# A change to a kernel

A Trainium2 kernel in Tile. Each change is traced through the code before it is run; then its result is given, and at the end why.

## The inputs

From the reference program:

~~~python
D_MODEL = 1024
BATCH = 1
SEQ = 256
DEPTH = 2
N_MIXERS = 2
N_A_LAYERS = (DEPTH + 1) // 2
N_B_LAYERS = DEPTH // 2
HGRN_EXPAND = 128
HGRN_HEADS = D_MODEL // HGRN_EXPAND
HGRN_FDIM = HGRN_HEADS * HGRN_EXPAND
HGRN_IDIM = D_MODEL // HGRN_HEADS
HGRN_CHUNK = 64
ATTN_HEADS = 8
ATTN_HEAD_DIM = D_MODEL // ATTN_HEADS
MOBA_BLOCK = 256
MOBA_TOPK = 3
MOBA_QCHUNK = 32
REL_BUCKETS = 32
REL_MAX_DISTANCE = 1024
D_FF = -(-(8 * D_MODEL) // (3 * 256)) * 256
RMS_EPS = 1e-6
kernel_name = "hgrn2_moba_interleaved_hybrid"
_drawn_inputs = setup_inputs
def setup_inputs(seed: int = 0) -> dict:
    key = jax.random.key(seed)
    ks = jax.random.split(key, 14)
    nrm = lambda k, shape, fan_in: jax.random.normal(k, shape, jnp.float32) * (fan_in ** -0.5)
    gain = lambda k, shape: 1.0 + 0.02 * jax.random.normal(k, shape, jnp.float32)
    return {
        "x": jax.random.normal(ks[0], (BATCH, SEQ, D_MODEL), jnp.float32),
        "norm_mix": gain(ks[1], (DEPTH, D_MODEL)),
        "norm_ffn": gain(ks[2], (DEPTH, D_MODEL)),
        "hgrn_w_in": nrm(ks[3], (N_A_LAYERS, D_MODEL, 2 * HGRN_FDIM + 2 * D_MODEL), D_MODEL),
        "hgrn_lb_logits": 1.0 + 0.1 * jax.random.normal(ks[4], (N_A_LAYERS + 1, HGRN_FDIM), jnp.float32),
        "hgrn_out_norm": gain(ks[5], (N_A_LAYERS, D_MODEL)),
        "hgrn_w_out": nrm(ks[6], (N_A_LAYERS, D_MODEL, D_MODEL), D_MODEL),
        "moba_w_in": nrm(ks[7], (N_B_LAYERS, D_MODEL, 3 * D_MODEL), D_MODEL),
        "moba_w_out": nrm(ks[8], (N_B_LAYERS, D_MODEL, D_MODEL), D_MODEL),
        "rel_bias_table": 0.5 * jax.random.normal(ks[9], (REL_BUCKETS, ATTN_HEADS), jnp.float32),
        "ffn_w13": nrm(ks[10], (DEPTH, D_MODEL, 2 * D_FF), D_MODEL),
        "ffn_w2": nrm(ks[11], (DEPTH, D_FF, D_MODEL), D_FF),
        "final_norm": gain(ks[12], (D_MODEL,)),
    }
def setup_inputs(seed=0):
    import zlib
    import numpy as np
    out = dict(_drawn_inputs(seed))
    spreads = {}
    factors = {'norm_mix': 3.82,
     'norm_ffn': 2.915,
     'hgrn_lb_logits': 6.041,
     'hgrn_out_norm': 4.554,
     'final_norm': 2.883}
    for name, (base, spread) in spreads.items():
        noise = np.random.default_rng([zlib.crc32(name.encode()), seed]).standard_normal(out[name].shape)
        drawn = base * np.exp(spread * noise) if base else spread * noise
        out[name] = __import__('jax').numpy.asarray(drawn.astype(out[name].dtype))
    for name, factor in factors.items():
        out[name] = (out[name] * factor).astype(out[name].dtype)
    return out
~~~

## The kernel

This version passes the check below. Parts that the changes do not touch are left out, as marked.

~~~python
from contextlib import ExitStack
import concourse.bass as bass
import concourse.tile as tile
from concourse import mybir
from concourse._compat import with_exitstack
from concourse.masks import make_identity
FT = mybir.dt.float32
FR = mybir.dt.float32r
I32 = mybir.dt.int32
U8 = mybir.dt.uint8
AF = mybir.ActivationFunctionType
OP = mybir.AluOpType
P = 128
S = 256
D = 1024
DFF = 2816
NH = 8
KT = D // P
FTN = DFF // P
EPS = 1e-6
SCALE = float(P) ** -0.5
MASKED = -1.0e30
MAGIC = 0x5F3759DF
CHUNK = 1024
# ... lines 25 to 31 stand in the diff
def quad(layer, k):
    return [("ffn_w2", layer, k + a, 512 * b, 512) for a, b in ((0, 1), (1, 0), (1, 1), (0, 0))]
def weight_plan():
    plan = []
    def token_major(name, c0):
# ... lines 37 to 42 left out
    def column(name, layer, c0, ks=range(KT)):
        for k in ks:
            plan.append((name, layer, k, c0, P))
# ... lines 46 to 55 left out
    def ffn(layer):
# ... lines 57 to 63 left out
        for j in range(4, FTN):
            column("ffn_w13", layer, P * j)
            column("ffn_w13", layer, DFF + P * j)
            if (j % 2 and 4 < j < FTN - 1) or j == FTN - 2:
                plan.extend(quad(layer, j - 5 + j // (FTN - 2)))
        last = [(k, nh) for k in range(FTN - 4, FTN) for nh in range(2)]
        for k, nh in last if layer else sorted(last, key=lambda p: p[::-1]):
            plan.append(("ffn_w2", layer, k, 512 * nh, 512))
    token_major("hgrn_w_in", 2 * D)
# ... lines 73 to 79 stand in the diff
    for h in range(NH):
        column("moba_w_in", 0, P * h)
        column("moba_w_in", 0, D + P * h)
    all_rows("moba_w_out")
    ffn(1)
# ... lines 85 to 88 left out
class Buf:
    def __init__(self, ring):
        self.ring, self.tile, self.readers, self.writers, self.held = ring, None, [], [], False
    def __getitem__(self, i):
        return self.tile[i]
class Ring:
    def __init__(self, make, bufs):
        self.make, self.bufs, self.past = make, bufs, []
    def new(self, held=False):
# ... lines 98 to 103 stand in the diff
    def new(self, held=False):
        b = Buf(self)
        b.held = held
        return b
    def first(self, order):
        best = None
        for s in self.slots:
            t = None if not s[2] else 0.0 if s[1] is None else order.done(s[1])
            if t is not None and (best is None or t < best[0]):
                best = t, s
        return best
# ... lines 115 to 119 left out
class Order:
# ... lines 121 to 123 left out
    def __init__(self):
        self.clock = {"V": 0.0, "A": 0.0, "G": 0.0, "S": 0.0}
        self.now = 0.0
        self.tile = 0.0
        self.dma = 0.0
        self.wait = {"V": [], "A": [], "G": [], "S": [], "T": []}
        self.seq = 0
    def op(self, eng, cost, fn, reads=(), writes=(), alloc=(), due=0.0, nbytes=0, early=None):
        o = Op()
        o.early = self.EARLY if early is None else early
        o.after, o.lag = None, 0.0
        o.eng, o.cost, o.fn, o.alloc, o.nbytes = eng, cost, fn, tuple(alloc), nbytes
        o.due, o.end, o.seq = self.tile + due, None, self.seq
        self.seq += 1
        deps = []
        for b in reads:
            deps += b.writers
        for b in writes:
            deps += b.readers
        o.deps = [d for d in dict.fromkeys(deps)]
        for b in reads:
            b.readers.append(o)
        for b in tuple(writes) + o.alloc:
            b.writers.append(o)
        self.wait[eng].append(o)
        return o
# ... lines 150 to 222 left out
    def need(self, cond):
        for _ in range(20000):
# ... lines 225 to 235 left out
        raise RuntimeError([(o.eng, o.due, o.fn) for w in self.wait.values() for o in w][:20])
# ... lines 237 to 251 left out
    def flush(self):
        while any(self.wait.values()):
            self.pump()
            self.now += 25.0
def cv(n, fast=False):
    return ((n / 2 if fast else n) + 66) / 0.96
def ca(n, ptr=0):
    return n / 1.2 + 93 + 93 * ptr
def cg(n):
    return 150 + 2.1 * n
def ct(n):
    return 4 * max(n, P) / 2.4 + 3
MM = 109.2
@with_exitstack
def hybrid_trunk(ctx: ExitStack, tc: tile.TileContext, wts, xT, par, gfin, tab, onehot, masks, out):
    nc = tc.nc
    V, A, G, T = nc.vector, nc.scalar, nc.gpsimd, nc.tensor
    ctx.enter_context(tc.manual_schedule())
    sb = ctx.enter_context(tc.tile_pool(name="sb", bufs=1))
    ps = ctx.enter_context(tc.tile_pool(name="ps", bufs=4, space=bass.MemoryType.PSUM))
    dr = ctx.enter_context(tc.tile_pool(name="dr", bufs=1, space=bass.MemoryType.DRAM))
    od = Order()
    rings = {}
    def cut(b, off, *dims):
        t = b.tile if hasattr(b, "ring") else b
        return bass.AP(tensor=t.tensor, offset=t.offset + off, ap=[list(t.ap[0])] + [list(d) for d in dims])
    def ring(tag, shape, bufs, dt=FT):
        if tag not in rings:
            rings[tag] = Ring(lambda: sb.tile(shape, dt, name=tag, tag=tag, bufs=bufs), bufs)
        return rings[tag]
    def new(tag, shape, bufs=1, dt=FT, held=False):
        return ring(tag, shape, bufs, dt).new(held)
    def alias(tag, other, shape, dt=FT):
        o = rings[other]
        rings[tag] = Ring(lambda: sb.tile(shape, dt, name=tag, tag=other, bufs=o.bufs), o.bufs)
        rings[tag].past = o.past
    def lay_out():
        sb.tile([P, 96], FT, name="lead")
        for t in ("whi", "wlo"):
            ring(t, [P, SUB], NSUB, FR).make()
        sb.tile([P, 48], FT, name="gap")
# ... lines 293 to 301 stand in the diff
        return b
    for g in "AB":
        rings["ps" + g] = Ring(lambda g=g: ps.tile([P, 512], FT, name="ps" + g, tag=g, bufs=4), 4)
    def bank(g, held=False):
        return rings["ps" + g].new(held)
# ... lines 307 to 313 left out
    class Mark:
        def __init__(self, end):
            self.end = end
    def wrote(b):
        b.writers = [Mark(od.now)]
    plan = weight_plan()
    RAW, NSUB = 6, 6
    lay_out()
    rings["raw"] = Slots([sb.tile([P, SUB], FT, name=f"raw{i}") for i in range(RAW)])
# ... lines 323 to 334 left out
    subs, at, then = [], 0, []
# ... lines 336 to 339 left out
    for si, (_, n) in enumerate(segs):
# ... lines 341 to 357 left out
    def make_subs(upto):
        while ws["made"] < min(upto, len(subs)):
# ... lines 360 to 366 left out
            src = {"": raws, "D": diffs, "S": raws, "T": sums}[kind][si]
# ... lines 368 to 372 left out
                ws["A"] = od.op("V", cv(n, True), lambda h=h, r=src, n=n: V.tensor_copy(h[:, :n], r[:, :n]), reads=[src], alloc=[h],
                      due=due - 10)
# ... lines 375 to 377 left out
            ov = od.op("V", cv(n), lambda h=h, lo=lo, r=src, o=o, n=n: V.tensor_tensor(
                lo[:, :n], r[:, o:o + n], h[:, :n].bitcast(FT), op=OP.subtract), reads=[src, h], alloc=[lo], due=due + .01)
# ... lines 380 to 392 left out
    diffs, sums, splits = {}, {}, []
# ... lines 394 to 399 left out
        od.op("V", cv(512), lambda: V.tensor_tensor(d.tile, a[:, :512], a[:, 512:], op=OP.subtract), reads=[a], alloc=[d],
              due=due - 1)
# ... lines 402 to 404 left out
        od.op("V", cv(SUB), lambda: V.tensor_tensor(halves(t.tile), halves(a.tile), cut(b, 512, (-512, 2), (1, 512)),
                                                    op=OP.add), reads=[a, b], alloc=[t],
              due=due - 8 if quads[si] == FTN - 6 else due + 1)
        if quads[si] == FTN - 6:
            od.op("V", cv(SUB), lambda: V.tensor_tensor(b.tile, a.tile, b.tile, op=OP.add), reads=[a], writes=[b],
                  due=due - 7).deps.append(loads[si + 1])
            return
        c0 = segs[si][0]
        od.op("G", 1000, lambda: nc.gpsimd.dma_start(b.tile, wts[c0 // CHUNK], accum_op=OP.add), writes=[b],
              nbytes=2 * 524288, due=due + 1)
    class Piece:
        def __init__(self, i, c, n):
            self.i, self.c, self.n = i, c, n
# ... lines 418 to 447 left out
    def mm(o, a, b, start=False, stop=False):
        T.matmul(o, a, b, start=start, stop=stop, skip_group_check=True)
    class X:
        def __init__(self, tag, k, bufs=2):
            self.h = new(f"{tag}h{k}", [P, S], bufs, FR, held=True)
            self.l = new(f"{tag}l{k}", [P, S], bufs, FR, held=True)
# ... lines 454 to 461 left out
        def free(self):
            for b in (self.h, self.l):
                b.held = False
                b.readers.append(Mark(od.now))
    def mm_w(o, w, x, start=False, stop=False):
        mm(o, w.hi, x.hi, start=start)
# ... lines 468 to 470 left out
        mm(o, w.hi, x.lo, stop=stop)
        od.main(MM, 1)
        od.pump()
    def mm_x(o, x, w, tt, start=False, stop=False, cost=2 * MM, tiles=2.0):
# ... lines 475 to 488 left out
    ones = ones128[:, 0:1]
# ... lines 490 to 494 left out
    for _ in range(8):
# ... lines 496 to 498 left out
    od.now = 1000.0
    pv = fixed("pv", [P, 8, KT])
    class Issued:
        def __init__(self, si):
            self.si = si
# ... lines 504 to 507 left out
    od.op("S", 60, lambda: A.dma_start(pv.tile, par), writes=[pv], nbytes=32768, due=-100)
# ... lines 509 to 519 left out
    bt = new("bt", [P, NH * 3 * P])
    bt.tile = bt.ring.make()
    def inside(tag, c0, n, bufs, b=bt):
        turn = [0]
        def make():
            turn[0] += 1
            c = c0 + n * ((turn[0] - 1) % bufs)
# ... lines 527 to 537 stand in the diff
    oh = fixed("oh", [33, NOH])
    tb = fixed("tb", [33, NH])
    V.memset(tb[32:33, :], MASKED)
    for z in (od.op("S", 60, lambda: nc.sync.dma_start(oh.tile, onehot), writes=[oh], nbytes=60000, due=100),
              od.op("S", 60, lambda: nc.sync.dma_start(tb[:32, :], tab), writes=[tb], nbytes=4000, due=100)):
        z.deps.append(Issued(13))
# ... lines 544 to 546 left out
        od.op("A", ca(S, 1), lambda: A.activation(hi.tile, hT[:, k, :], AF.Copy, scale=gain(g)[:, k:k + 1]),
              reads=[h, pv], alloc=[hi], due=due)
        od.op("V", 396, lambda: V.scalar_tensor_tensor(lo.tile, hT[:, k, :], gain(g)[:, k:k + 1], hi.tile.bitcast(FT),
                                                       op0=OP.mult, op1=OP.subtract),
              reads=[h, pv, hi], alloc=[lo], due=due + .1)
    class Stats:
        def __init__(self):
            self.acc = None
        def add(self, fn, n, bs, due):
            if self.acc is None:
                self.acc = a = new("sqacc", [P, 512], 2)
                od.op("A", ca(n), lambda: A.activation(a[:, :n], fn(), AF.Square), reads=bs, alloc=[a], due=due)
            else:
                a = self.acc
                s = new("sq", [P, 512], 2)
# ... lines 562 to 591 stand in the diff
            c = bank(g)
            def spread():
                for tt in range(2):
                    T.transpose(c[:, tt * P:tt * P + P], y[:, tt:tt + 1].to_broadcast([P, P]), ident)
            od.op("T", 220, spread, reads=[y], alloc=[c], due=due, early=700.0)
            self.row = r = new("rrow", [P, S], 2)
            od.op("A", ca(S), lambda: A.activation(r.tile, c[:, :S], AF.Copy), reads=[c], alloc=[r], due=due - 40)
# ... lines 599 to 603 left out
            od.op("V", cv(512), lambda: V.tensor_tensor(t.tile, flat(), row.tile.unsqueeze(1).to_broadcast([P, 2, S]),
                                                        op=OP.mult), reads=[b, row], alloc=[t], due=due)
            od.op("V", cv(512), lambda: V.tensor_tensor(h2, t.tile, h2, op=OP.add), reads=[t], writes=hb[2 * i:2 * i + 2], due=due)
        else:
            od.op("V", cv(512), lambda: V.tensor_tensor(h2, flat(), h2, op=OP.add), reads=[b], writes=hb[2 * i:2 * i + 2], due=due)
# ... lines 609 to 624 left out
        for kk in ks:
# ... lines 626 to 653 left out
    def feature_major(name, layer, c0, x, g):
        b = main_bank(g)
        for k in range(KT):
            mm_w(b[:, :S], piece(name, layer, k, c0, P), x[k], start=(k == 0), stop=(k == KT - 1))
        wrote(b)
        b.held = False
        return b
    st0 = Stats()
    x0 = {k: X("x", k) for k in range(KT)}
    for k in range(KT):
        split_x(x0, k, 0, 8 * k - 5)
    for i in range(4):
# ... lines 666 to 672 stand in the diff
        od.op("V", 80, lambda i=i: V.tensor_tensor(le[:, i], gain(5 + i), lbm.tile, op=OP.subtract), reads=[lbm],
              writes=[le], due=50)
    od.op("A", 110, lambda: A.activation(le.tile, le.tile, AF.Exp), reads=[le], writes=[le], due=50)
    od.op("V", 80, lambda: V.tensor_tensor(lbm.tile, le[:, 0], le[:, 1], op=OP.add), reads=[le], writes=[lbm], due=60)
    od.op("V", 120, lambda: V.reciprocal(lbm.tile, lbm.tile), reads=[lbm], writes=[lbm], due=60)
    od.op("V", 80, lambda: V.tensor_tensor(lb.tile, le[:, 0], lbm.tile, op=OP.mult), reads=[le, lbm], writes=[lb], due=60)
    od.op("V", 80, lambda: V.tensor_scalar(oml.tile, lb.tile, -1.0, 1.0, op0=OP.mult, op1=OP.add), reads=[lb],
          writes=[oml], due=60)
    xs = {k: X("x", k) for k in range(KT)}
# ... lines 682 to 684 left out
        due = 72 + 1.5 * k
        od.op("V", 396, lambda: V.scalar_tensor_tensor(f.tile, hT[:, k, :], gain(0)[:, k:k + 1], st0.row.tile,
                                                       op0=OP.mult, op1=OP.mult), reads=[st0.row, hb[k]],
              alloc=[f], due=due)
        od.op("A", ca(S), lambda: A.activation(hi.tile, f.tile, AF.Copy), reads=[f], alloc=[hi], due=due)
        od.op("V", cv(S), lambda: V.tensor_tensor(lo.tile, f.tile, hi.tile.bitcast(FT), op=OP.subtract),
              reads=[f, hi], alloc=[lo], due=due)
    for k in range(KT):
        scaled_x(k)
    ii = new("ii", [P, 2, D])
    ii.tile = ii.ring.make()
    ii.ring.past.append(ii)
    def evac_i(nh, tt, b):
        od.op("A", ca(512, 1), lambda: A.activation(ii[:, tt, 512 * nh:512 * nh + 512], b[:, :], AF.Copy,
                                                    scale=st0.col[:, tt:tt + 1]),
# ... lines 700 to 705 left out
        od.op("G", 300, lambda t=t: G.memset(t.tile, 0.0), writes=[t], due=0)
    us = {}
    sto = Stats()
    def normed(h, b, due):
        if h:
            return b, lambda: b[:, :S]
        t = new("xsf", [P, S], 3)
# ... lines 713 to 724 stand in the diff
            b = bank("A", held=True)
            r = Ring(lambda: b.tile, 1)
            user = Buf(r)
            user.readers, user.writers = b.readers, b.writers
            r.past.append(user)
            scored[i] = b, r, user
            return b
        b, r, _ = scored[i]
# ... lines 733 to 748 stand in the diff
            b, src = normed(h, b, 6)
            sg = new("sgf", [P, S], 2)
# ... lines 751 to 757 stand in the diff
                  reads=[f], alloc=[k2], due=7)
            for m in (1, 2, 4, 8, 16, 32):
                a, t = self.tot[m], new(f"tot{2 * m}", [P, S // (2 * m)], 2)
                self.tot[2 * m] = t
                def prod(a=a, t=t):
                    v = a.tile.rearrange("p (b z) -> p b z", z=2)
                    G.tensor_tensor(t.tile, v[:, :, 0], v[:, :, 1], op=OP.mult)
                od.op("G", cg(S // (2 * m)), prod, reads=[a], alloc=[t], due=8)
        def query(self, b):
# ... lines 767 to 773 stand in the diff
            od.op("V", cv(S), lambda: V.tensor_tensor(plain(), par(src()), par(sg.tile), op=OP.mult),
                  reads=[b, sg], alloc=[mov], due=6)
            k1, ev = self.k1, self.even
            od.op("G", cg(P), lambda: G.tensor_tensor(
                ev[:, EVEN].rearrange("p (a t) -> p a t", a=2), cut(mov, P, (192, 2), (1, 64)),
# ... lines 779 to 900 stand in the diff
                  reads=[b3], writes=[pm], due=due)
            far = pm.writers[-1]
            def s0e():
                v = b0[:, :384].rearrange("p (a y x) -> p a y x", a=2, y=3)[:, :, 0:3:2]
                V.copy_predicated(pm[:, 0:3:2].rearrange("p a (x z) -> p a z x", z=2),
                                  mk[:, :2 * P].rearrange("p (a z x) -> p a z x", a=2, z=2), v)
            for n, fn in ((P, lambda: take(2, cut(b0, 64, (192, 2), (2, 32), (1, 2)))),
                          (P, lambda: take(4, cut(b, 0, (64, 2), (4, 16), (1, 4)))),
                          (P, lambda: take(8, cut(b, P, (64, 2), (8, 8), (1, 8)))), (S, s0e)):
                od.op("V", cv(n) + 170, fn, reads=[b0, b, mk], writes=[pm], due=due).deps.append(far)
            self.pm = pm
            if before:
                before.result()
# ... lines 914 to 965 stand in the diff
    banks = [main_bank("B") for _ in range(4)]
    for k in range(KT):
        out_rows("hgrn_w_out", 0, k, us, banks, KT, lambda i: residual(i, banks[i], x1, 2, st1, sto.row, 4 * i))
    st1.finish("B", 30)
    REP = 16
    scr = dr.tile([P, NOH], FT, name="scr")
# ... lines 972 to 977 left out
    od.op("A", ca(P), lambda: A.activation(heads(tbh.tile), many, AF.Copy), reads=[tb], alloc=[tbh], due=40)
    od.op("V", cv(P), lambda: V.tensor_tensor(heads(tbl.tile), many, heads(tbh.tile.bitcast(FT)), op=OP.subtract),
          reads=[tb, tbh], alloc=[tbl], due=40)
    od.op("A", ca(NOH), lambda: A.activation(ohr.tile, oh.tile, AF.Copy), reads=[oh], alloc=[ohr], due=40)
# ... lines 982 to 989 left out
    od.op("G", 1000, lambda: G.dma_start(scr, e.tile), reads=[e], writes=[scr_b], nbytes=4 * P * NOH, due=80)
# ... lines 991 to 997 left out
    at = [si for si, (c0, _) in enumerate(segs) if c0 >= c][0] + 26
    tables = [(r, 64, 1, rows(r, 1, 64)) for r in range(0, P, 64)]
    tables += [(r, REP, j, rows(off - r, NOH - 1, REP)) for r in range(0, P, REP) for j, off in ((0, 255), (2, 511))]
    for i, (r, n, j, src) in enumerate(tables):
# ... lines 1002 to 1032 left out
        for half in range(2):
# ... lines 1034 to 1042 left out
    class Strassen:
        def __init__(self, layer, x, stats, main, places, quadrants, turns, also=None):
# ... lines 1045 to 1049 left out
            od.op("V", 80, lambda: V.tensor_scalar(self.minus.tile, stats.col.tile, -1.0, None, op0=OP.mult),
                  reads=[stats.col], alloc=[self.minus], due=20)
# ... lines 1052 to 1086 left out
                od.op("A", ca(512), lambda b=b: A.activation(g.tile, b[:, :], AF.Copy), reads=[b], alloc=[g], due=0)
                b = g
            od.op("V", cv(S), lambda: V.tensor_tensor(s.tile, b[:, :S], row.tile, op=OP.mult),
                  reads=[b, row], alloc=[s], due=due)
            od.op("A", ca(S), lambda: A.activation(s.tile, s.tile, AF.Silu), reads=[s], writes=[s], due=due)
# ... lines 1092 to 1096 left out
                od.op("V", cv(S), lambda: V.tensor_tensor(u[:, c], b[:, S:], s.tile, op=OP.mult), reads=[b, s], due=due,
                      **(dict(writes=[u]) if j % 2 else dict(alloc=[u])))
# ... lines 1099 to 1163 left out
        def early(self, p):
# ... lines 1165 to 1208 left out
    def turned(i, nh):
        b = bank("B")
        def turn():
# ... lines 1212 to 1217 left out
    for nh, tt in ((0, 1), (0, 0), (1, 0), (1, 1)):
# ... lines 1219 to 1224 left out
        q, at = quadrants[tt, nh]
# ... lines 1226 to 1240 left out
    def evac_v(nh, tt, b):
        if tt == 0:
            for h in range(4 * nh, 4 * nh + 4):
# ... lines 1244 to 1247 left out
                o = od.op("V", cv(P) + 60, lambda w=w, c=c: V.scalar_tensor_tensor(
                    w[:, P:], b[:, c], st2.col[:, 0:1], w[:, :P].bitcast(FT), op0=OP.mult, op1=OP.subtract),
                    reads=[b, st2.col, w], writes=[w], due=4)
            return
        od.op("A", ca(512, 1), lambda: A.activation(vv[:, tt, 512 * nh:512 * nh + 512], b[:, :], AF.Copy,
                                                    scale=st2.col[:, tt:tt + 1]), reads=[b, st2.col], writes=[vv], due=4)
    token_major("moba_w_in", 2 * D, x2, "A", evac_v, 1, (("hi", "hi"), ("hi", "lo"), ("lo", "hi")))
# ... lines 1255 to 1261 stand in the diff
        od.op("V", cv(S), lambda: V.tensor_tensor(k.tile, kb[:, :S], st2.row.tile, op=OP.mult), reads=[kb, st2.row],
              alloc=[k], due=4)
        od.op("A", ca(S), lambda: A.activation(kh.tile, k.tile, AF.Copy), reads=[k], alloc=[kh], due=5)
        od.op("A", ca(P), lambda: A.activation(qs[:, :P], q[:, P:], AF.Copy), reads=[q], alloc=[qs], due=5)
        od.op("V", cv(P), lambda: V.tensor_tensor(qs[:, P:], q[:, P:], qs[:, :P].bitcast(FT), op=OP.subtract),
# ... lines 1267 to 1275 left out
        def scores():
            mm(b[:, P:384], qs[:, :P], kh.tile, start=True)
            mm(b[:, P:384], qs[:, P:], kh.tile)
            mm(b[:, P:384], qs[:, :P], kl.tile)
            mm(b[:, :P], q[:, :P], k[:, :P], stop=True)
# ... lines 1281 to 1304 left out
        b3 = bank("B")
        def values():
            w = vsplit[h]
            mm(b3[:, :S], w[:, :P], ph.tile, start=True)
            mm(b3[:, :S], w[:, P:], ph.tile)
            mm(b3[:, :S], w[:, :P], pl.tile)
            mm(b3[:, P:S], vv[:, 1, hs], pt(slice(0, P)), stop=True)
# ... lines 1312 to 1335 left out
    def flip_h(tt, half):
        b = bank("A")
        def turn():
# ... lines 1339 to 1349 left out
    FIN = ((1, 0, 256), (0, 0, 512), (1, 256, 256))
    class Final:
        def __init__(self, tt):
            self.tt = tt
            self.y = new("raw", [P, SUB], RAW)
            self.g = new("raw", [P, SUB], RAW)
            self.s = new("fs", [P, 3], 2)
# ... lines 1357 to 1464 left out
~~~

## The check

Each version is built for the chip and then run in the instruction-level simulator with its race detector on. The run must end, and the outputs must be finite and agree with the reference within bounds. A version can fail by a data race, a semaphore race, a deadlock, NaN or inf, wrong values, a read of memory that it has not written, or a refusal by the build. The simulator fills memory that was never written with NaN and refuses most reads of bytes that still belong to an earlier tile. Tile gives a tile its slot at its first write; tiles of one tag take their slots in the order in which the code first writes them, while other ready work may be reordered; a deadlock over slots is found when the kernel is built.

## Change 1, to the kernel above

~~~diff
--- before.py
+++ after.py
@@ -25,7 +25,6 @@
 SUB = 1024
 FIRST = (512, 512, 512, 512)
 LEVELS = (2, 4, 8, 16)
-JOINT = {4: 20, 8: 24, 16: 32, 32: 48, 64: 0}
 EVEN = slice(56, 56 + P)
 NOH = 640
 BUCKET_STARTS = tuple(range(17)) + (21, 27, 35, 46, 59, 77, 99, 128, 166, 216)
@@ -73,7 +72,9 @@
     for h in range(NH):
         column("hgrn_w_in", 0, D + P * h)
         column("hgrn_w_in", 0, P * h)
-        column("hgrn_w_in", 0, 3 * D + P * h)
+        if h:
+            column("hgrn_w_in", 0, 3 * D + P * h - P)
+    column("hgrn_w_in", 0, 4 * D - P)
     all_rows("hgrn_w_out")
     ffn(0)
     token_major("moba_w_in", 2 * D)
@@ -98,6 +99,14 @@
         b = Buf(self)
         b.held = held
         return b
+class Past(list):
+    def __init__(self, base):
+        self.base = base
+    def __len__(self):
+        return list.__len__(self) + len(self.base)
+    def __getitem__(self, i):
+        n = list.__len__(self)
+        return list.__getitem__(self, i) if -i <= n else self.base[i + n]
 class Slots:
     def __init__(self, tiles):
         self.slots = [[t, None, True] for t in tiles]
@@ -293,9 +302,11 @@
         for k in range(KT):
             for part in "hl":
                 ring(f"x{part}{k}", [P, S], 2, FR).make()
-        for m in (1, 2, 4, 8, 16, 32, 64):
+        for m in (1, 2):
             for part in "qk":
                 ring(f"{part}{m}", [P, S], 2).make()
+        for m in (4, 8, 16, 32, 64):
+            ring(f"kq{m}", [P, 512], 2).make()
     def fixed(tag, shape, dt=FT):
         b = new(tag, shape, 1, dt)
         b.tile = b.ring.make()
@@ -527,11 +538,14 @@
             return b.tile[:, c:c + n]
         rings[tag] = Ring(make, bufs)
         return c0 + n * bufs
-    at = inside("so", 0, S, 3)
-    at = inside("xsf", at, S, 3)
-    at = inside("q128", at + 24, P, 2)
-    at = inside("k128", at + 32, P, 2)
+    inside("so", 0, S, 6)
+    at = inside("xsf", 3 * S, S, 3)
+    at = inside("cross", at + 56, P, 2)
     pm_at = at + 40
+    at = pm_at + 6 * P
+    for m in (4, 8, 16, 32, 64):
+        at = inside(f"tot{m}", at, S // m, 2)
+    small_at = at
     mk = fixed("mk", [P, NMK], U8)
     o = od.op("S", 60, lambda: nc.sync.dma_start(mk.tile, masks), writes=[mk], nbytes=NMK * P, due=65)
     o.deps.append(Issued(11))
@@ -562,30 +576,31 @@
                 od.op("A", ca(n), lambda: A.activation(s[:, :n], fn(), AF.Square), reads=bs, alloc=[s], due=due)
                 od.op("V", cv(n), lambda: V.tensor_tensor(a[:, :n], a[:, :n], s[:, :n], op=OP.add),
                       reads=[s, a], writes=[a], due=due)
-        def add_half(self, i, fn, bs, due):
-            c = slice(i % 2 * S, i % 2 * S + S)
-            if i % 2 == 0:
-                self.part = new(*(("sqacc", [P, 512], 2) if self.acc is None else ("sq", [P, 512], 2)))
-            s = self.part
-            od.op("A", ca(S), lambda: A.activation(s[:, c], fn(), AF.Square), reads=bs if i % 2 == 0 else [*bs, s],
-                  due=due, **(dict(alloc=[s]) if i % 2 == 0 else dict(writes=[s])))
-            if i % 2 and self.acc is None:
-                self.acc = s
-            elif i % 2:
-                a = self.acc
-                od.op("V", cv(512), lambda: V.tensor_tensor(a.tile, a.tile, s.tile, op=OP.add), reads=[s, a], writes=[a],
-                      due=due)
         def finish(self, g, due, pow_cost=500):
             a = self.acc
             b = bank(g)
             od.op("V", cv(S), lambda: V.tensor_tensor(a[:, :S], a[:, :S], a[:, S:], op=OP.add), reads=[a], writes=[a],
                   due=due)
+            self.sums(a, b, due)
+            self.root(b, 0, g, due, pow_cost)
+        def sums(self, a, b, due):
             def sums():
                 for tt in range(2):
                     mm(b[:, tt:tt + 1], a[:, tt * P:tt * P + P], ones, start=(tt == 0), stop=True)
             od.op("T", 430, sums, reads=[a], alloc=[b], due=due, early=700.0)
+        def root(self, b, at, g, due, pow_cost=500):
             v = new("nv", [P, 2], 2)
-            od.op("V", 80, lambda: V.tensor_scalar(v.tile, b[:, :2], 1.0 / D, EPS, op0=OP.mult, op1=OP.add),
+            src = lambda: b[:, :2]
+            if at:
+                t, src = new("sq", [P, 512], 2), lambda: t[:, :2]
+                od.op("A", ca(2 * NH), lambda b=b: A.activation(t[:, :2 * NH], b[:, at:at + 2 * NH], AF.Copy), reads=[b], alloc=[t],
+                      due=due - 40)
+                def total():
+                    for n in (NH, NH // 2, NH // 4):
+                        V.tensor_tensor(t[:, :n], t[:, :n], t[:, n:2 * n], op=OP.add)
+                od.op("V", 400, total, reads=[t], writes=[t], due=due - 40)
+                b = t
+            od.op("V", 80, lambda: V.tensor_scalar(v.tile, src(), 1.0 / D, EPS, op0=OP.mult, op1=OP.add),
                   reads=[b], alloc=[v], due=due - 40)
             self.col = y = new("ny", [P, 2], 4)
             od.op("G", pow_cost, lambda: G.tensor_tensor(y.tile, v.tile, mhalf, op=OP.pow), reads=[v], alloc=[y], due=due)
@@ -666,7 +681,11 @@
         st0.add(lambda i=i: hT[:, 2 * i:2 * i + 2, :].rearrange("p j t -> p (j t)"), 512,
                 [*hb[2 * i:2 * i + 2], x0[2 * i].h], 16 + 8 * i)
     st0.finish("A", 15)
-    lbm, le, lb, oml = (fixed(n, [P, KT]) if n != "le" else fixed(n, [P, 2, KT]) for n in ("lbm", "le", "lb", "oml"))
+    lbm, le, lb, oml = (Buf(None) for _ in range(4))
+    for i, t in enumerate((lbm, lb, oml)):
+        t.tile = bt.tile[:, small_at + KT * i:small_at + KT * i + KT]
+    le.tile = bt.tile[:, small_at + 3 * KT:small_at + 5 * KT].rearrange("p (i k) -> p i k", i=2)
+    assert small_at + 5 * KT <= NH * 3 * P, small_at
     od.op("V", 80, lambda: V.tensor_tensor(lbm.tile, gain(5), gain(6), op=OP.max),
           reads=[pv, x0[3].l], writes=[lbm], due=50)
     for i in range(2):
@@ -713,12 +732,15 @@
         od.op("V", cv(S), lambda: V.tensor_tensor(t.tile, b[:, :S], st0.row.tile, op=OP.mult), reads=[b, st0.row],
               alloc=[t], due=due)
         return t, lambda: t.tile
-    turn = [rings["k16"].make() for _ in range(2)]
-    def alternate():
-        turn.append(turn.pop(0))
-        return turn[1]
-    rings["k16"].make = alternate
-    zeroed = od.op("G", 1400, lambda: [G.memset(t, 0.0) for t in turn], due=0)
+    def two(ring, of=lambda t: t):
+        turn = [of(ring.make()) for _ in range(2)]
+        def alternate():
+            turn.append(turn.pop(0))
+            return turn[1]
+        ring.make = alternate
+        return turn
+    zeros = list(two(rings["q1"]))
+    zeroed = od.op("G", 1400, lambda: [G.memset(t, 0.0) for t in zeros], due=0)
     scored = {}
     def score_bank(h, i):
         if h == 0:
@@ -733,16 +755,17 @@
         u = r.new()
         scored[i] = b, r, u
         return u
+    def part(o, keys, moving, g, start=True, stop=True):
+        T.matmul(o, keys[:, 32 * g:32 * g + 32], moving, start=start, stop=stop, skip_group_check=True,
+                 tile_position=(0, 32 * g))
     class Core:
         def __init__(self, h, before):
             self.h, self.before = h, before
             self.f = new("ff", [P, S], 2)
-            self.so = new("so", [P, S], 3)
-            self.Q = {m: new(f"q{m}", [P, S], 2) for m in (4, 8, 16, 32, 64)}
-            self.even = new("q2", [P, S], 2)
-            self.k1 = new("k1", [P, S], 2)
-            self.K = {m: new(f"k{m}", [P, S], 2) for m in (2, 4, 8, 16, 32)}
-            self.K[64], self.kk = new("k128", [P, P], 2), new("k64", [P, S], 2)
+            self.so = new("so", [P, S], 6)
+            self.KQ = {m: new(f"kq{m}", [P, 512], 2) for m in (4, 8, 16, 32, 64)}
+            self.even, self.k1, self.k2 = new("q2", [P, S], 2), new("k1", [P, S], 2), new("k2", [P, S], 2)
+            self.kz, self.cross = new("q1", [P, S], 2), new("cross", [P, P], 2)
             self.tot = {1: self.f}
         def forget(self, b):
             h, f = self.h, self.f
@@ -751,7 +774,7 @@
             od.op("A", ca(S), lambda: A.activation(sg.tile, src(), AF.Sigmoid), reads=[b], alloc=[sg], due=6)
             od.op("A", ca(S, 2), lambda: A.activation(f.tile, sg.tile, AF.Identity, scale=oml[:, h:h + 1],
                                                       bias=lb[:, h:h + 1]), reads=[sg, oml, lb], alloc=[f], due=6)
-            k1, k2 = self.k1, self.K[2]
+            k1, k2 = self.k1, self.k2
             od.op("A", ca(P), lambda: A.activation(k1[:, :P].rearrange("p (a t) -> p a t", a=2), first(f, 1), AF.Identity,
                                                    scale=-1.0, bias=1.0), reads=[f], alloc=[k1], due=7)
             od.op("A", ca(P), lambda: A.activation(second(k2, 1), second(f, 1), AF.Identity, scale=-1.0, bias=1.0),
@@ -767,7 +790,7 @@
             f = self.f
             b, src = normed(self.h, b, 6)
             sg = new("sgq", [P, S], 3)
-            self.mov = mov = new("mov", [P, 512], 2)
+            self.mov = mov = new("mov", [P, 512], 4)
             plain = lambda: mov[:, P:384].rearrange("p (a z t) -> p a z t", a=2, z=2)
             par = lambda t: t.rearrange("p (a t z) -> p a z t", a=2, z=2)
             od.op("A", ca(S), lambda: A.activation(sg.tile, src(), AF.Sigmoid), reads=[b], alloc=[sg], due=6)
@@ -779,122 +802,113 @@
                 k1[:, :P].rearrange("p (a t) -> p a t", a=2), op=OP.mult), reads=[mov, k1], alloc=[ev], due=8)
             for n, m in enumerate((1, 2, 4, 8, 16, 32, 64)):
                 self.step(m, 9 + 3 * n)
-            self.scores(30)
         def gate(self, b):
             so = self.so
-            b, src = normed(self.h, b, 12)
-            od.op("A", ca(S), lambda: A.activation(so.tile, src(), AF.Sigmoid), reads=[b], alloc=[so], due=12)
+            od.op("A", ca(S), lambda: A.activation(so.tile, b[:, :S], AF.Sigmoid), reads=[b], alloc=[so], due=12)
         def step(self, m, due):
-            Q, K, tot = self.Q, self.K, self.tot[m]
-            if m < 64:
-                k, kn = self.k1 if m == 1 else K[2], K[2]
-                n = P // m
-                bc = lambda z: cut(tot, z, (n + 1 - 2 * z, 2), (2, n // 2), (0, m))
-                if m == 1:
-                    q, pair = self.mov, self.tot[2]
-                    od.op("V", cv(P), lambda: V.tensor_tensor(
-                        cut(q, 0, (385, 2), (64, 2), (2, 32)), cut(q, P, (192, 2), (1, 2), (2, 32)),
-                        cut(tot, 0, (P + 1, 2), (2, 2), (4, 32)), op=OP.mult), reads=[q, tot], writes=[q], due=due)
-                    od.op("V", cv(P), lambda: V.tensor_tensor(
-                        cut(q, 1, (383, 2), (64, 2), (2, 32)), cut(q, 192, (64, 2), (1, 2), (2, 32)),
-                        cut(pair, 0, (64, 2), (1, 2), (2, 32)), op=OP.mult), reads=[q, pair], writes=[q], due=due)
-                    od.op("V", cv(P), lambda: V.tensor_tensor(
-                        first(kn, 1), k[:, :P].rearrange("p (a t) -> p a t", a=2), second(tot, 1), op=OP.mult),
-                        reads=[k, tot], writes=[kn], due=due).deps.append(kn.writers[0])
-                    return
-                elif m == 2:
-                    q, qn = self.mov, Q[4]
-                    of = lambda z: cut(q, 64 * z, (448 - P * z, 2), (2, 32), (1, 2))
-                else:
-                    q, qn = Q[m], Q[2 * m]
-                    of = lambda z: (first, second)[z](q, m)
-                od.op("V", cv(P), lambda: V.tensor_tensor(second(qn, m), of(1), bc(0), op=OP.mult), reads=[q, tot],
-                      alloc=[qn], due=due)
-                o = od.op("A", ca(P), lambda: A.activation(first(qn, m), of(0), AF.Copy), reads=[q], writes=[qn],
-                          due=due + .1)
-                o.deps.append(qn.writers[0])
-                kk, kn = self.kk, K[2 * m]
-                if m == 2:
-                    od.op("V", cv(P), lambda: V.tensor_tensor(first(kk, m), first(k, m), bc(1), op=OP.mult),
-                          reads=[k, tot], alloc=[kk], due=due)
-                    o = od.op("A", ca(P), lambda: A.activation(second(kk, m), second(k, m), AF.Copy), reads=[k],
-                              writes=[kk], due=due + .1)
-                    o.deps.append(kk.writers[0])
-                else:
-                    od.op("V", cv(P), lambda: V.tensor_tensor(first(kk, m), first(kk, m), bc(1), op=OP.mult),
-                          reads=[kk, tot], writes=[kk], due=due)
+            tot, k2 = self.tot[m], self.k2
+            n = P // m
+            if m == 1:
+                q, pair, k = self.mov, self.tot[2], self.k1
+                od.op("V", cv(P), lambda: V.tensor_tensor(
+                    cut(q, 0, (385, 2), (64, 2), (2, 32)), cut(q, P, (192, 2), (1, 2), (2, 32)),
+                    cut(tot, 0, (P + 1, 2), (2, 2), (4, 32)), op=OP.mult), reads=[q, tot], writes=[q], due=due)
+                od.op("V", cv(P), lambda: V.tensor_tensor(
+                    cut(q, 1, (383, 2), (64, 2), (2, 32)), cut(q, 192, (64, 2), (1, 2), (2, 32)),
+                    cut(pair, 0, (64, 2), (1, 2), (2, 32)), op=OP.mult), reads=[q, pair], writes=[q], due=due)
+                od.op("V", cv(P), lambda: V.tensor_tensor(
+                    first(k2, 1), k[:, :P].rearrange("p (a t) -> p a t", a=2), second(tot, 1), op=OP.mult),
+                    reads=[k, tot], writes=[k2], due=due).deps.append(k2.writers[0])
+            elif m == 2:
+                k, q, y, d = k2, self.mov, self.KQ[4], ((2 * m, 64 // m), (1, m))
+                o = od.op("V", cv(P), lambda: V.tensor_tensor(
+                    cut(y, 0, (384 + m, 2), *d), first(k, m), cut(tot, 1, (n - 1, 2), (2, n // 2), (0, m)), op=OP.mult),
+                    reads=[k, tot], alloc=[y], due=due)
+                od.op("V", cv(P), lambda: V.tensor_tensor(
+                    cut(y, S + m, (-P - m, 2), *d), cut(q, 64, (320, 2), (2, 32), (1, 2)),
+                    cut(tot, 0, (n + 1, 2), (2, n // 2), (0, m)), op=OP.mult), reads=[q, tot], writes=[y],
+                    due=due).after = o
+                od.op("A", ca(P), lambda: A.activation(cut(y, m, (384 - m, 2), *d), second(k, m), AF.Copy), reads=[k],
+                      writes=[y], due=due + .1).after = o
+                od.op("A", ca(P), lambda: A.activation(
+                    cut(y, S, (m - P, 2), *d), cut(q, 0, (448, 2), (2, 32), (1, 2)), AF.Copy), reads=[q], writes=[y],
+                    due=due + .1).after = o
+            elif m < 64:
+                x, y, d = self.KQ[m], self.KQ[2 * m], ((2 * m, P // m), (1, m))
+                o = od.op("V", cv(S), lambda: V.tensor_tensor(
+                    cut(y, 0, (S + m, 2), *d), cut(x, 0, (S + m, 2), *d), cut(tot, 1, (-1, 2), (2, n), (0, m)), op=OP.mult),
+                    reads=[x, tot], alloc=[y], due=due)
+                od.op("A", ca(S), lambda: A.activation(cut(y, m, (S - m, 2), *d), cut(x, m, (S - m, 2), *d), AF.Copy),
+                      reads=[x], writes=[y], due=due + .1).after = o
                 if m == 8:
-                    at = lambda t: cut(t, 0, (4 * m, 32 // m), (P + 2 * m, 2), (1, 2 * m))
-                    od.op("A", ca(P), lambda: A.activation(at(kn), at(kk), AF.Copy), reads=[kk], alloc=[kn],
-                          due=due + .2).deps.append(zeroed)
-                    return
-                od.op("A", ca(P), lambda: A.activation(
-                    joint(kn, 2 * m).rearrange("p (b z i) -> p b z i", z=2, i=2 * m),
-                    cut(kk, 0, (4 * m, 32 // m), (P + 2 * m, 2), (1, 2 * m)), AF.Copy), reads=[kk], alloc=[kn], due=due + .2)
-                return
-            self.q128 = q = new("q128", [P, P], 2)
-            Q, k = Q[64], self.kk
-            def last():
-                A.activation(q[:, :64], Q[:, P:192], AF.Copy, scale=tot[:, 3:4])
-                A.activation(q[:, 64:], Q[:, 192:], AF.Copy)
-                A.activation(k[:, :64], k[:, :64], AF.Copy, scale=tot[:, 1:2])
-            od.op("A", 3 * ca(64) + 186, last, reads=[Q, k, tot], writes=[k], alloc=[q], due=due)
+                    kz, e = self.kz, (1, 16)
+                    od.op("A", ca(P), lambda: A.activation(cut(kz, 0, (32, 4), (P + 16, 2), e), cut(y, 0, (32, 4), (400, 2), e),
+                                                           AF.Copy), reads=[y], alloc=[kz], due=due + .2).deps.append(zeroed)
+            else:
+                x, c = self.KQ[64], self.cross
+                od.op("V", cv(P), lambda: V.tensor_tensor(
+                    c.tile.rearrange("p (a t) -> p a t", a=2), cut(x, 0, (P, 2), (1, 64)), cut(tot, 1, (2, 2), (0, 64)),
+                    op=OP.mult), reads=[x, tot], alloc=[c], due=due)
         def scores(self, due):
-            h, Q, K, mov = self.h, self.Q, self.K, self.mov
+            h, KQ, k2, mov = self.h, self.KQ, self.k2, self.mov
             pm = pms[h % 2]
             moff = {2: 2 * P, 4: 3 * P, 8: 4 * P}
             def take(m, src):
                 d = ((2 * m, 64 // m), (1, m))
                 V.copy_predicated(cut(pm, m, (S - m, 2), *d), cut(mk, moff[m], (64, 2), (m, 64 // m), (1, m)), src)
-            def part(o, keys, moving, g, n):
-                T.matmul(o, keys[:, n * g:n * g + n], moving, start=True, stop=True, skip_group_check=True,
-                         tile_position=(0, n * g))
             def level(b, c, m):
-                keys = joint(K[m], m)
+                x = KQ[m]
                 for g in range(4):
-                    z, j, p = g % 2, g // 2, b[32 * g:32 * g + 32, :]
-                    if m == 32:
-                        at, to = m + 96 * z + 64 * j, 2 * P * z + 64 * j + m * (1 - z)
-                        part(p[:, to:to + m], keys, Q[m][:, at:at + m], g, m)
-                    elif m == 16:
+                    p, k = b[32 * g:32 * g + 32, :], 32 * g
+                    z, j = (g % 2, g // 2) if m == 32 else (g // 2, 0)
+                    if m == 16:
                         for z in range(2):
-                            at, to = m + 32 * g + (P - m) * z, 2 * P * z + 32 * g + m * (1 - z)
-                            part(p[:, to:to + m], K[m][:, P * z:P * z + P], Q[m][:, at:at + m], g, 32)
+                            at = 32 * g + m * (1 - z)
+                            part(p[:, 2 * P * z + at:2 * P * z + at + m], self.kz[:, P * z:P * z + P],
+                                 x[:, S - P * z + at:S - P * z + at + m], g)
+                    elif m > 16:
+                        at = 64 * j + m * (1 - z)
+                        part(p[:, 2 * P * z + at:2 * P * z + at + m], x[:, 384 * z:384 * z + P],
+                             x[:, S - P * z + at:S - P * z + at + m], g)
                     else:
-                        part(cut(p, c + 16 * g, (64, 2), (m, 16 // m), (1, m)), keys,
-                             cut(Q[m], m + 32 * g, (P - m, 2), (2 * m, 16 // m), (1, m)), g, 32)
+                        for z in range(2):
+                            part(cut(p, c + 64 * z + 16 * g, (m, 16 // m), (1, m)), x[:, 384 * z:384 * z + P],
+                                 cut(x, S - P * z + k + m * (1 - z), (2 * m, 16 // m), (1, m)), g)
             b0, b, b3 = (score_bank(h, i) for i in range(3))
-            ev, keys, before = self.even, K[64], self.before
+            self.sums, ev, before = b, self.even, self.before
+            earlier = before and before.before
             def products():
                 for a, (c, to) in enumerate(((64, 64), (S, 192))):
                     for g in range(4):
-                        part(cut(b0[32 * g:32 * g + 32, :], to + 16 * g, (64, 2), (1, 16)), K[2][:, a * P:a * P + P],
-                             cut(mov, c + 16 * g, (P, 2), (1, 16)), g, 32)
+                        part(cut(b0[32 * g:32 * g + 32, :], to + 16 * g, (64, 2), (1, 16)), k2[:, a * P:a * P + P],
+                             cut(mov, c + 16 * g, (P, 2), (1, 16)), g)
                 for g in range(4):
                     part(cut(b0[32 * g:32 * g + 32, :], 16 * g, (320, 2), (1, 16)), ones128,
-                         cut(ev, EVEN.start + 16 * g, (64, 2), (1, 16)), g, 32)
+                         cut(ev, EVEN.start + 16 * g, (64, 2), (1, 16)), g)
                 for i, m in enumerate((4, 8)):
                     level(b, P * i, m)
-                for m in (16, 32):
+                for m in (16, 32, 64):
                     level(b3, 0, m)
-                for z in range(2):
-                    to = 2 * P * z + 64 * (1 - z)
-                    part(b3[64 * z:64 * z + 64, to:to + 64], keys, Q[64][:, 64 + 64 * z:P + 64 * z], z, 64)
-                mm(b3[:, P:2 * P], self.kk[:, :P], self.q128.tile, start=True, stop=True)
+                for g in range(4):
+                    keys = self.cross if g < 2 else KQ[64]
+                    part(b3[32 * g:32 * g + 32, P:192], keys, self.cross[:, 64:], g)
+                    part(b3[32 * g:32 * g + 32, 192:S], keys, KQ[64][:, 192:S], g)
+                if earlier:
+                    earlier.squares(b)
                 if before:
                     before.values()
-            reads = [ev, mov, self.kk, self.q128, *K.values(), *Q.values()]
+            reads = [ev, mov, k2, self.kz, self.cross, *KQ.values()]
             kw = dict(reads=reads, alloc=[b0, b, b3]) if h else dict(reads=reads, writes=[b0, b, b3])
             if before:
                 before.b4 = score_bank(h - 1, 3)
-                kw["reads"] += [ii, before.pm]
+                kw["reads"] += [ii, before.pm] + ([earlier.sq] if earlier else [])
                 kw["alloc"].append(before.b4)
             if h == 0:
                 for t in (b0, b, b3):
                     od.op("A", ca(384), lambda t=t: A.activation(t[:, :3 * P], pm.tile.rearrange("p a t -> p (a t)"), AF.Copy),
                           reads=[pm], alloc=[t], due=due - 25)
-            o = od.op("T", 1600, products, due=due, early=2800.0, **kw)
-            o.lag = 1200.0
+            o = od.op("T", 1600, products, due=due, early=2800.0 if h < 4 else 1500.0, **kw)
+            o.lag = 1200.0 if h < 4 else 600.0
             if h == 0:
                 o.deps += b0.writers[:1] + b.writers[:1] + b3.writers[:1]
             od.op("A", ca(3 * P), lambda: A.activation(pm.tile.rearrange("p a t -> p (a t)"), b3[:, :3 * P], AF.Copy),
@@ -914,52 +928,86 @@
         def values(self):
             pm, b4 = self.pm, self.b4
             hs = slice(self.h * P, self.h * P + P)
-            mm(b4[:, :S], ii[:, 0, hs], pm[:, 0:2, :].rearrange("p a t -> p (a t)"), start=True)
-            mm(b4[:, P:S], ii[:, 1, hs], pm[:, 2, :], stop=True)
+            for g in range(4):
+                part(b4[32 * g:32 * g + 32, :S], ii[:, 0, hs], pm[:, 0:2, :].rearrange("p a t -> p (a t)"), g, stop=False)
+            for g in range(4):
+                part(b4[32 * g:32 * g + 32, P:S], ii[:, 1, hs], pm[:, 2, :], g, start=False)
+        def squares(self, b):
+            for tt in range(2):
+                for g in range(4):
+                    c = 384 + 2 * self.h + tt
+                    part(b[32 * g:32 * g + 32, c:c + 1], self.sq[:, P * tt:P * tt + P], ones, g)
         def finish(self):
-            self.b4 = score_bank(self.h, 3)
-            od.op("T", ct(S) + ct(P), self.values, reads=[ii, self.pm], alloc=[self.b4], due=0)
+            self.b4, b, last = score_bank(self.h, 3), self.sums, self.before
+            def values():
+                self.values()
+                last.squares(b)
+            od.op("T", 700, values, reads=[ii, self.pm, last.sq], writes=[b], alloc=[self.b4], due=0,
+                  early=700.0)
             self.result()
+            od.op("T", 300, lambda: self.squares(b), reads=[self.sq], writes=[b], due=0)
         def result(self):
             h, so, b4 = self.h, self.so, self.b4
-            due = 30
+            due = 14
             us[h] = X("x", h)
             hi, lo = us[h].h, us[h].l
             u = new("u", [P, S], 3)
             od.op("V", 396, lambda: V.scalar_tensor_tensor(u.tile, b4[:, :S], gain(4)[:, h:h + 1], so.tile, op0=OP.mult,
                                                            op1=OP.mult), reads=[b4, so], alloc=[u], due=due)
-            sto.add_half(h, lambda: b4[:, :S], [b4], due)
+            self.sq = sq = new("sq", [P, 512], 2)
+            od.op("A", ca(S), lambda: A.activation(sq[:, :S], b4[:, :S], AF.Square), reads=[b4], alloc=[sq], due=due)
             od.op("A", ca(S), lambda: A.activation(hi.tile, u.tile, AF.Copy), reads=[u], alloc=[hi], due=due)
             od.op("V", cv(S), lambda: V.tensor_tensor(lo.tile, u.tile, hi.tile.bitcast(FT), op=OP.subtract),
                   reads=[u, hi], alloc=[lo], due=due)
     for i, (tag, n, pad) in enumerate((("sgf", S, 16), ("ff", S, 48), ("mov", 512, 56))):
         sb.tile([P, pad], FT, name=f"gap{i}")
         ring(tag, [P, n], 2).make()
+    r, turn = rings["mov"], []
+    r.bufs = 4
+    def four(make=r.make):
+        turn.append(len(turn) % 4)
+        return make() if turn[-1] < 2 else sb.tile([P, 512], FT, name="yt", tag="yt", bufs=2)
+    r.make = four
     first = lambda b, m: cut(b, 0, (P + m, 2), (2 * m, 64 // m), *[(1, m)][:m - 1])
-    joint = lambda b, m: b[:, JOINT[m]:JOINT[m] + P]
     second = lambda b, m: cut(b, m, (P - m, 2), (2 * m, 64 // m), *[(1, m)][:m - 1])
     c = None
     for h in range(NH):
-        c = Core(h, c)
+        last, c = c, Core(h, c)
         xx = xs if h else x0
         c.forget(feature_major("hgrn_w_in", 0, D + P * h, xx, "B"))
         c.query(feature_major("hgrn_w_in", 0, P * h, xx, "B"))
-        c.gate(feature_major("hgrn_w_in", 0, 3 * D + P * h, xx, "B"))
+        if last:
+            last.gate(feature_major("hgrn_w_in", 0, 3 * D + P * (h - 1), xs, "B"))
+        c.scores(22 if h else 30)
         if h == 0:
             for k in range(KT):
                 x0[k].free()
+    c.gate(feature_major("hgrn_w_in", 0, 3 * D + P * (NH - 1), xs, "B"))
     c.finish()
+    for k in range(KT):
+        xs[k].free()
+    sto.root(c.sums, 384, "A", 40)
     for b, _, u in scored.values():
         b.readers += u.readers + u.writers
         b.held = False
-    for k in range(KT):
-        xs[k].free()
-    sto.finish("A", 40)
+    rings["mov"].bufs = 2
     ring("yt", [P, 2, S], 2)
     for n, m in enumerate((1, 2, 4, 8, 16, 32, 64)):
-        alias(f"hh{n}", f"q{m}", [P, S], FR)
-        alias(f"hl{n}", f"k{m}", [P, S], FR)
+        if m < 4:
+            alias(f"hh{n}", f"q{m}", [P, S], FR)
+            alias(f"hl{n}", f"k{m}", [P, S], FR)
+            continue
+        pair = []
+        def half(i, pair=pair, m=m, turn=None):
+            if not pair:
+                pair += [sb.tile([P, 512], FR, name=f"kq{m}", tag=f"kq{m}", bufs=2) for _ in range(2)]
+            turn.append(turn.pop(0))
+            return pair[turn[0]][:, S * i:S * i + S]
+        for i, hl in enumerate("hl"):
+            rings[f"h{hl}{n}"] = r = Ring(lambda i=i, half=half, turn=[0, 1]: half(i, turn=turn), 2)
+            r.past = Past(rings[f"kq{m}"].past)
     alias("lg", "mov", [P, 512])
+    alias("kf", "ff", [P, S])
     alias("pt", "sq", [P, 512])
     x1 = {k: X("x", k) for k in range(KT)}
     st1 = Stats()
@@ -1255,7 +1303,7 @@
     ao = {}
     def attend(h, qb, kb):
         hs = slice(h * P, h * P + P)
-        q, k = new("sgf", [P, S], 2), new("ff", [P, S], 2)
+        q, k = new("sgf", [P, S], 2), new("kf", [P, S], 2)
         kh, kl, qs, ph, pl = (rings[f"hl{i}"].new() for i in range(1, 6))
         od.op("V", 396, lambda: V.scalar_tensor_tensor(q.tile, qb[:, :S], SCALE, st2.row.tile, op0=OP.mult, op1=OP.mult),
               reads=[qb, st2.row], alloc=[q], due=2)
~~~

### Trace

1. Hunks in order.
- `JOINT` goes; the plan moves gate columns to head h-1, with `4 * D - P` last.
- `Past` is a list with a base.
- `lay_out`: q/k for m = 1, 2, and `kq4..64` at [P,512], 2 slots.
- Inside `bt`: `so` x6, `xsf` from 3S, `cross`, `tot4..64`, then lbm/lb/oml/le.
- `Stats`: `add_half` goes; `finish` splits into `sums` and `root`.
- `two` moves zeroed tiles to tag q1.
- `Core`: KQ replaces Q, K and kk; `cross` replaces q128/k128; scores and values use 32-column tiles; `squares` writes columns 384.. of score bank 1.
- `mov` gets 4 slots, two of them tag yt; the head loop is reordered; `hh`/`hl` become halves of kq tiles; `kf` aliases ff.

2. Plan against consumption. The plan gives f(h), q(h), then g(h-1) if h, then g(7) at 3D + 7P = 4D - P. The loop calls forget, query, then `last.gate(... P * (h - 1), xs)`, and after it gate 7. Heads 0, 1 and 7 agree. Gate 0 now uses `xs`, already scaled by `st0.row`, so reading `b[:, :S]` without `normed` is right.

3. `bt` layout, in columns. so 0..1536; xsf 768..1536; cross 1592..1848; pm_at 1888, end 2656; tot4 to 2784, tot8 to 2848, tot16 to 2880, tot32 to 2896, tot64 to 2904; small 2904..2944, under 3072. Does xsf collide with so? `normed` copies only at h = 0, now twice. so slot 3 belongs to head 3, whose gate runs in head 4, long after those copies were read by the head 0 ops. Both are regions of one tile, so Tile orders them as well.

4. lb and oml are `Buf(None)` with `.tile` set at once; `le[:, i]` indexes a [P,2,8] view. They are only in reads and writes, never `alloc`, so the printed `op` needs no ring for them. Written before `forget` reads them.

5. KQ layout from m = 2. y = KQ[4]: scaled keys go to 0 and 386, copied keys to 2 and 384; scaled queries to 258 and 128, copied queries to 256 and 130. So keys of half 0 fill 0..127, queries of half 1 128..255, queries of half 0 256..383, keys of half 1 384..511. The four writes cover all 512 columns. Sources equal the old `first`/`second` and `of(0)`/`of(1)`.

6. m = 4..32. Is the tot index still right once queries and keys share an instruction? Columns 0..255: first halves times tot[1+2b]. Old keys of half 0 used odd tot from 1; old queries of half 1 used `cut(tot, n + 1..)`, also odd, since n is even. Columns 256..511: second halves times tot[2b]; old queries of half 0 used even from 0, old keys of half 1 used offset 1 + n - 1 = n, even. All four match. The copy starts at m and at 256, the complementary halves. The last trip, m = 32: n = 4, tot[0..7] of 8 entries.

7. `kz`. Destination 32g and 144 + 32g; source 32g and 400 + 32g, which are half 0 first sixteens and half 1 second sixteens (384 + 16). Maximum index 255. The rest must be zero: both q1 tiles are made by `two`, zeroed by G, and the copy has `.deps.append(zeroed)`; `alternate` returns the two in turn and nothing else writes them in this phase. Closed.

8. Levels. m = 16, g = 1: z = 0 moves x[304:320] to columns 48..63; z = 1 moves x[160:176] to 288..303; both equal the old `to`. m = 32, g = 3: z = 1, j = 1, keys x[480:512], moving x[192:224], columns 320..351, as before. m = 64, g = 0, 1: columns 64..127, moving x[320:384]; g = 2, 3: columns 256..319, moving x[128:192]. m = 4, 8: the same output columns; keys now hold unwanted rows, but the old `joint` keys did too, and `take` writes only under `mk`. They are finite.

9. `cross`: x[0:64] times tot[1] and x[128:192] times tot[3], the old `last`. g < 2 uses scaled keys, g >= 2 uses KQ[64] columns 64..127; moving columns 64..127 of cross, then KQ[64] 192..255. This gives the old b3[:, P:2P].

10. PSUM bits. `values` opens b4 with `start=True` per quadrant over :S, then adds P:S without start; in each quadrant the bits are set, so it accumulates. The Trainium skill (PSUM) says start clears bits over bank x written quadrants, not data. `squares` uses start in bank 1, clearing bits only; nothing in that bank accumulates across matmuls. Data in columns 384.. survive because `score_bank` hands out one physical tile and level writes stay under 256 while the preload stays under 384.

11. `squares` coverage. Scores(h) handles h-2: h = 2..7 gives heads 0..5; `finish` gives 6 and then 7. Columns 384..399, all four quadrants, are written. For h = 1, `earlier` is `before.before` = None. `sq` of head h-2 exists, since result(h-2) ran in scores(h-1). With 2 slots, sq(h+1) reuses sq(h-1), whose reader products(h+1) was queued first. No slot cycle.

12. `root` at 384: copies 16 columns, folds 8, 4, 2; index parity is tt throughout, so t[:, :2] is the two token sums. Its read waits on `c.sums` writers, which include both finish ops. `t` is a third `sq`, reusing sq(6) after its read. In the at = 0 case `src` still reads `b`.

13. Held banks: all four A banks are held when `root` calls `bank("A")`. Does it hang? `bank` only makes a Buf and the printed `op` only queues; the next printed statements add u.readers and clear `held` before another matmul pumps. The read of `c.sums` is already registered. Closed.

14. `mov`/yt. Heads 0, 1 mov, 2, 3 yt, 4, 5 mov, 6, 7 yt. The later yt ring starts with an empty past, so could a residual claim a slot before products(7) read its tile? The residual reads `sto.row`, which needs squares(7), which follows products(7). Closed. `turn` in the enclosing scope is not rebound in printed lines.

15. hh/hl. `half` makes two tiles; the first call on either ring returns pair[1], the second pair[0]. `Past`, own length 0: index -2 gives base[-2] (head 6); length 1: index -2 gives base[-1] (head 7). The tile first written takes head 6's slot, in agreement. How `Ring` indexes `past` is left out. hh and hl use disjoint columns 0..255 and 256..511.

16. `.after = o` replaces `.deps.append`; `op` initialises `after`, but its use in the pump is left out. A reader of y still waits on every writer, because all are in `writers`. The new writes with steps -130 and -126 stay within 0..511, and the instruction encoding is step/count pairs; a negative step was already read by `cut(b, 512, (-512, 2), ...)`.

17. Space: 14 tags x 2 x 1 KiB = 28 KiB against 8 + 20 = 28 KiB; yt existed, and tot4..64 and lb move into bt. No growth.

18. No fault follows from the printed lines. The riskiest new access is the reuse of score bank 1 for running squares, read in `root`; it is closed by the fixed tile of `score_bank` and by the `writes=[b]` of `finish`. The remaining doubt is the omitted `Ring` and pump code. The forecast is a pass.

Verdict before the run: it passes the check (chance of passing: 75 in 100).

### Result

The version passed the check.

## Why change 1 passed

A near version read memory that it had not written, or went out of bounds:

~~~text
RuntimeError: Attempt to read data for sbuf tensor sq_2358 (id: 296) accessed memory that's potentially conflicting with
  - sq_257 (line 289, id: 54)
~~~

From that version to this one:

~~~diff
--- before.py
+++ after.py
@@ -594,5 +594,5 @@
             if at:
                 t, src = new("sq", [P, 512], 2), lambda: t[:, :2]
-                od.op("A", ca(2 * NH), lambda: A.activation(t[:, :2 * NH], b[:, at:at + 2 * NH], AF.Copy), reads=[b], alloc=[t],
+                od.op("A", ca(2 * NH), lambda b=b: A.activation(t[:, :2 * NH], b[:, at:at + 2 * NH], AF.Copy), reads=[b], alloc=[t],
                       due=due - 40)
                 def total():
~~~

The version passes, and the near version shows one place where it breaks easily: `root`. The call `sto.root(c.sums, 384, "A", 40)` queues a copy of the 16 square sums, then rebinds `b = t` in the same scope so that the next op can list `reads=[b]`. `od.op` only queues its function, and the pump runs it later. A Python closure looks a name up when it is called, so a plain lambda would find `b` equal to `t`.

The line `lambda b=b: A.activation(t[:, :2 * NH], b[:, at:at + 2 * NH], AF.Copy)` fixes the score bank at definition.

The near version differs only there. Its copy becomes `t[:, :16]` from `t[:, 384:400]`, columns that the new `sq` tile has not written. The message names a read of `sq_2358` against bytes of the earlier `sq_257`: an `sq` tile read as source, not PSUM. The message does not name the op, but only this lambda differs from the version that passes, so `sq_2358` is `t`. `reads=[b]` was evaluated at once, so the op still waited for the bank; only its operand was wrong.

The deciding rule is Python's late binding in the code, together with the checker's refusal to read an earlier tile's bytes.

On a chip. No chip run of this version is shown, and a pass in the simulator leaves that open.

The trace in hindsight. The forecast was right. Step 12 came nearest: it followed the 16 columns, the folds 8, 4, 2 and `src`, but closed without asking which `b` the queued lambda sees after `b = t`, so the `b=b` that decides the case is never mentioned. Step 18 named the right access, the read in `root`, but credited `score_bank` and `writes=[b]`, which do not protect the operand. The pass settles, for the simulator, the doubts left on the omitted `Ring` indexing in step 15 and the pump's use of `.after` in step 16; both steps rested on left-out lines.

To carry over. When a change queues a lambda for later and rebinds one of its names afterwards in the same function, check that the lambda captured the old value, for example by a default argument.
